# A change to a kernel

A Trainium2 kernel in Tile. Each change is traced through the code before it is run; then its result is given, and at the end why.

## The inputs

From the reference program:

~~~python
D_MODEL = 1024
BATCH = 1
SEQ = 256
DEPTH = 1
MEM_LEN = 256
D_MIX = D_MODEL
D_RWKV = D_MIX // 2
D_CONV = D_MIX - D_RWKV
RWKV_HEAD = 64
RWKV_HEADS = D_RWKV // RWKV_HEAD
CONV_WIDTH = 31
DECAY_LORA = 64
AAA_LORA = 64
MV_LORA = 32
GATE_LORA = 128
XA_HEADS = 4
XA_HEAD_DIM = D_MODEL // XA_HEADS
D_FF = -(-8 * D_MODEL // (3 * 256)) * 256
RMS_EPS = 1e-6
LN_EPS = 1e-5
GN_EPS = 64e-5
DECAY_SCALE = math.exp(-0.5)
N_RWKV_COLS = 3 * D_RWKV + DECAY_LORA + AAA_LORA + GATE_LORA
N_IN_FIRST = 2 * D_CONV + N_RWKV_COLS
N_IN_REST = N_IN_FIRST + MV_LORA
DEPTH_2 = 2
N_MIXERS = 2
N_A_LAYERS = (DEPTH_2 + N_MIXERS - 1) // N_MIXERS
N_B_LAYERS = DEPTH_2 // N_MIXERS
ATTN_HEAD_DIM = 128
ATTN_HEADS = D_MODEL // ATTN_HEAD_DIM
MOBA_BLOCK = 256
MOBA_TOPK = 3
Q_CHUNK = 128
ROPE_THETA = 10000.0
SSM_EXPAND = 2
SSM_D_INNER = SSM_EXPAND * D_MODEL
SSM_HEAD_DIM = 64
SSM_HEADS = SSM_D_INNER // SSM_HEAD_DIM
SSM_GROUPS = 8
SSM_HEADS_PER_GROUP = SSM_HEADS // SSM_GROUPS
def setup_inputs(seed=0):
    out = dict(first_inputs(seed))
    for name, value in second_inputs(seed + 1).items():
        if name != "x":
            out[name + "_2"] = value
    return out
def setup_inputs(seed=0):
    import zlib
    import numpy as np
    out = dict(_drawn_inputs(seed))
    spreads = {}
    factors = {'conv_ln_b': 3.551,
     'k_k': 7.281,
     'lnx_b': 4.956,
     'ffn1_norm_2': 3.38,
     'ffn2_norm_2': 3.835,
     'attn_q_norm_2': 8.0,
     'attn_k_norm_2': 8.0,
     'ssm_conv_b_2': 4.496,
     'ssm_norm_2': 8.103}
    for name, (base, spread) in spreads.items():
        noise = np.random.default_rng([zlib.crc32(name.encode()), seed]).standard_normal(out[name].shape)
        drawn = base * np.exp(spread * noise) if base else spread * noise
        out[name] = __import__('jax').numpy.asarray(drawn.astype(out[name].dtype))
    for name, factor in factors.items():
        out[name] = (out[name] * factor).astype(out[name].dtype)
    return out
~~~

## The kernel

This version passes the check below. Parts that the changes do not touch are left out, as marked.

~~~python
import math
from contextlib import ExitStack
import numpy as np
import concourse.bass as bass
import concourse.tile as tile
from concourse import mybir
F32 = mybir.dt.float32
F32R = mybir.dt.float32r
I32 = mybir.dt.int32
AF = mybir.ActivationFunctionType
ALU = mybir.AluOpType
AX = mybir.AxisListType
PSUM = bass.MemoryType.PSUM
ADD, SUB, MUL, MAX, MIN, POW = ALU.add, ALU.subtract, ALU.mult, ALU.max, ALU.min, ALU.pow
# ... lines 15 to 49 left out
    same = (p // 64) == (f // 64)
# ... lines 51 to 70 left out
def bmid(ap, n):
    return ap.unsqueeze(1).broadcast_to([ap.shape[0], n, ap.shape[1]])
def blast(ap, n):
    s = list(ap.shape)
    return ap.unsqueeze(len(s)).broadcast_to(s + [n])
# ... lines 76 to 79 left out
def _build(ctx, nc, tc, a):
    def mkpool(n, b, **k):
        return ctx.enter_context(tc.tile_pool(name=n, bufs=b, **k))
    cp = mkpool("cp", 1)
    praw = mkpool("praw", 2)
    pw = mkpool("pw", 4)
    p8 = mkpool("p8", 7)
    pr8 = mkpool("pr8", 1)
# ... lines 88 to 91 left out
    psb = mkpool("psb", 4, space=PSUM)
    mixing = ExitStack()
    psa = mixing.enter_context(tc.tile_pool(name="psu", bufs=3, space=PSUM))
    psf = mixing.enter_context(tc.tile_pool(name="psf", bufs=1, space=PSUM))
    V, S, G, PE = nc.vector, nc.scalar, nc.gpsimd, nc.tensor
# ... lines 97 to 106 left out
    def small(n):
        return pt.tile([128, n], F32, name="sm", tag="sm")
    def bank(pool=psb):
        return pool.tile([128, 2, 256], F32, name="bk", tag="bk" if pool is psb else "acc")
# ... lines 111 to 119 left out
    raw0 = praw.tile([128, 2048], F32, name="raw")
# ... lines 121 to 139 left out
    def rw(n, w):
        return row[:, ROW[n] - 512:ROW[n] - 512 + w]
# ... lines 142 to 145 left out
    def unit(src, wide=False, ahead=False, eng=None):
        nunit[0] += 1
        if wide and nunit[0] % 3 == 0:
            r = pr8.tile([128, 2048], F32, name="raw8")
        else:
            r = praw.tile([128, 2048], F32, name="raw")
        nc.sync.dma_start(r, src)
        if ahead:
            h = p8.tile([128, 2048], F32R, name="wh8", tag="s8")
            l = p8.tile([128, 2048], F32R, name="wl8", tag="s8")
            for i in range(2):
                c = slice(i * 1024, i * 1024 + 1024)
                S.copy(h[:, c], r[:, c])
                V.tensor_tensor(l[:, c], r[:, c], f(h[:, c]), SUB)
            return [h[:, 0:1024], h[:, 1024:2048]], [l[:, 0:1024], l[:, 1024:2048]]
        hs, ls = [], []
        for i in range(2):
            c = slice(i * 1024, i * 1024 + 1024)
            h = pw.tile([128, 1024], F32R, name="wh")
            S.copy(h, r[:, c])
            l = pw.tile([128, 1024], F32R, name="wl")
            (eng or V).tensor_tensor(l, r[:, c], f(h), SUB)
            hs.append(h)
            ls.append(l)
        return hs, ls
    class Unit(list):
        def __init__(self, src, ahead=False, eng=None):
            super().__init__(([], []))
            self.src, self.ahead, self.eng, self.n, self.dead = src, ahead, eng or V, 0, set()
        def load(self):
            nunit[0] += 1
            p, n = (pr8, "raw8") if nunit[0] % 3 == 0 else (praw, "raw")
            self.raw = p.tile([128, 2048], F32, name=n)
            nc.sync.dma_start(self.raw, self.src)
        def cast(self):
            c = slice(self.n * 1024, self.n * 1024 + 1024)
            if self.ahead:
                if self.n == 0:
                    self.t = p8.tile([128, 2048], F32R, name="wh8", tag="s8"), p8.tile([128, 2048], F32R, name="wl8", tag="s8")
                h, l = (t[:, c] for t in self.t)
            else:
                h, l = pw.tile([128, 1024], F32R, name="wh"), pw.tile([128, 1024], F32R, name="wl")
            S.copy(h, self.raw[:, c])
            self.eng.tensor_tensor(l, self.raw[:, c], f(h), SUB)
            self[0].append(h)
# ... lines 191 to 206 stand in the diff
            if Plan.ahead:
                return False
            Plan.ahead = 1
        elif not u.ahead:
            if Plan.live == 4:
                return False
            Plan.live += 1
        load_more()
        u.cast()
        if u.n == 2:
            Plan.at += 1
            load_more()
        return True
    def need(u, i):
        while isinstance(u, Unit) and u.n <= i:
            assert feed()
    def done(u, i):
        if isinstance(u, Unit) and i not in u.dead:
            u.dead.add(i)
            if not u.ahead:
                Plan.live -= 1
# ... lines 228 to 236 stand in the diff
        mm(bk[:, m], h[:, sl], xh[:, k], k == 0 and m == 0, False)
        mm(bk[:, m], h[:, sl], xl[:, k], False, False)
        mm(bk[:, m], l[:, sl], xh[:, k], False, k == last)
    def lin_pair(bks, us, xh, xl, k, last=7):
        for u in us:
            need(u, k // 4)
            if k % 4 == 3:
                done(u, k // 4)
        for lo_ in (False, True):
            for bk, (h, l) in zip(bks, us):
                h, l = h[k // 4], l[k // 4]
                for m in range(2):
                    sl = slice(k % 4 * 256 + m * 128, k % 4 * 256 + m * 128 + 128)
                    if lo_:
                        mm(bk[:, m], h[:, sl], xl[:, k], False, k == last)
                    else:
                        mm(bk[:, m], h[:, sl], xh[:, k], k == 0 and m == 0, False)
                        mm(bk[:, m], l[:, sl], xh[:, k], False, False)
    def linF(u, xh, xl, pool=None):
        bk = bank(pool or psb)
        for k in range(8):
            for m in range(2):
# ... lines 259 to 267 stand in the diff
            t = slice(m * 128, m * 128 + 128)
            mm(bk[:, m], xh[:, k, t], h[:, sl], k == 0 and m == 0, False)
            mm(bk[:, m], xl[:, k, t], h[:, sl], False, False)
            mm(bk[:, m], xh[:, k, t], l[:, sl], False, k == 7)
    def new_acc():
        return [bank(psa) for _ in range(4)]
    def flat(bk):
        return bk.rearrange("p a b -> p (a b)")
    def wide_step(bks, us, xh, xl, k, halves=(0, 1)):
        u, i = us[k // 4], k % 4 // 2
        need(u, i)
        if k % 2 and halves[-1]:
            done(u, i)
# ... lines 281 to 283 left out
        for th in halves:
# ... lines 285 to 288 left out
            mm(o, xl[:, k, t], h, False, k == 7)
    def down_part(acc, u, hh, hl, th, o, k, first, last):
        t, c = slice(th * 128, th * 128 + 128), slice(o * 512, o * 512 + 512)
        need(u, k)
        if th and o:
            done(u, k)
        h, l = u[0][k][:, c], u[1][k][:, c]
        bk = flat(acc[2 * th + o])
        mm(bk, hh[:, k, t], h, first and k == 0, False)
        mm(bk, hh[:, k, t], l, False, False)
        mm(bk, hl[:, k, t], h, False, last and k == 1)
# ... lines 300 to 317 stand in the diff
                    down_part(acc, v, hh, hl, th, o, k, False, True)
                fin.done(th, o)
                if th and o == 0 and fin.post is not None:
# ... lines 321 to 328 stand in the diff
        for k in range(2):
            for th in range(2):
                for o in range(2):
                    down_part(acc, u, hh, hl, th, o, k, first, False)
                    n += 1
                    if n % every == 0:
                        yield
    def run(g):
        for _ in g:
            pass
    def split(src, tag="f", hi=None, lo=None):
        hh = s2(tag, F32R) if hi is None else hi
        S.copy(hh, src)
        hl = s2(tag, F32R) if lo is None else lo
        V.tensor_tensor(hl, src, f(hh), SUB)
        return hh, hl
    def colsum(sqs, pool=psb):
        bk = bank(pool)
# ... lines 347 to 357 left out
        bk = bank(pool)
# ... lines 359 to 363 left out
    def sumsq(srcs, tag="n"):
        acc = None
        for j, src in enumerate(srcs):
# ... lines 367 to 372 left out
            acc = sq
    class Pre:
        def __init__(self, gname, gi=0):
            self.sq, self.g = [], (gname, gi)
        def step(self, j, src):
# ... lines 378 to 380 left out
            for m in range(2):
                k = 2 * j + m
                S.mul(self.xh[:, k], src[:, m], pc(gname, gi + k))
                V.scalar_tensor_tensor(self.xl[:, k], src[:, m], pc(gname, gi + k), f(self.xh[:, k]), MUL, SUB)
            sq = s2("n")
            S.activation(sq, src, AF.Square)
            if len(self.sq) == 1 and j < 3:
                G.tensor_tensor(sq, self.sq.pop(), sq, ADD)
            self.sq.append(sq)
        def r(self, pool=psb):
            return rstd(colsum(self.sq, pool), 1.0 / 1024, 1e-6)
    class PreT:
        def __init__(self, gname, gi=0):
            self.g, self.xh, self.ss = (gname, gi), None, small(4)
        def square(self, th, o, src):
            sq = s2("n")
            S.activation(flat(sq), src, AF.Square, accum_out=self.ss[:, 2 * th + o:2 * th + o + 1])
        def turn(self, xt, th, q):
            if self.xh is None:
                self.xh, self.xl = s8(F32R), s8(F32R)
            bk = flat(bank())
            for i in range(4):
                k = 4 * q + i
                PE.transpose(bk[:, i * 128:i * 128 + 128], xt[:, th, k * 128:k * 128 + 128], ident)
# ... lines 405 to 415 stand in the diff
            V.tensor_tensor(v, p[:, :, 0], p[:, :, 1], ADD)
            return rstd(v, 1.0 / 1024, 1e-6)
    class Fin:
        def __init__(self, xt, acc, nxt, post=None):
            self.xt, self.acc, self.nxt = xt, acc, nxt
            self.late = []
            if post is not None:
                self.gb = [flat(pcv.tile([128, 2, 256], F32, name="cv")) for _ in range(2)]
                for o in range(2):
                    nc.sync.dma_start(self.gb[o], a[post][o * 512:o * 512 + 512].partition_broadcast(128))
            self.post = post
# ... lines 427 to 432 stand in the diff
            if th:
                self.late.append(lambda: self.turn(1, o))
        def update(self, th, o):
            xt, c = self.xt, slice(o * 512, o * 512 + 512)
            x, y = xt[:, th, c], flat(self.acc[2 * th + o])
            if self.post is None:
                V.tensor_tensor(x, x, y, ADD)
                if self.nxt is None:
                    nc.sync.dma_start(a["out"][:, th, c], x)
                return
            if o == 0:
                self.ss = small(2)
            sq = s2("n")
            S.activation(flat(sq), y, AF.Square, accum_out=self.ss[:, o:o + 1])
            if o == 0:
                return
# ... lines 449 to 454 stand in the diff
                t = flat(s2())
                V.scalar_tensor_tensor(t, y, r, self.gb[o], MUL, MUL)
                V.tensor_tensor(x, x, t, ADD)
    def quads(xt):
        return [xt[:, 2 * j:2 * j + 2] for j in range(4)]
    def advance(gens):
        for g in list(gens):
            if next(g, "end") == "end":
                gens.remove(g)
    def lockstep(gens, fill=(), later=(), pace=1):
        gens, fill = list(gens), list(fill)
        while gens or fill:
            advance(gens)
            advance(fill)
            for _ in range(pace):
                advance(later)
    def seq(*gens):
        for g in gens:
            yield from g
    def weave(fill, chains):
# ... lines 475 to 486 stand in the diff
                    left.append((s, i, g))
                    continue
                w = next(g, "end")
                if w != "end":
# ... lines 491 to 498 stand in the diff
        for k in range(8):
            if transposed:
                linT_step(out[0], u, xh, xl, k)
            else:
                for m in range(2):
                    lin_step(out[0], u, xh, xl, k, m)
            if k % every == every - 1:
                yield
    def wide(us, out, late=(), halves=False):
        us, late = us(), list(late)
        out.extend((bank(psa), bank(psa)))
        if halves:
            for th in range(2):
                for k in range(8):
                    wide_step(out, us, xh, xl, k, (th,))
                    if k % 2:
                        if late:
                            late.pop(0)()
                        yield
            return
        for k in range(8):
            wide_step(out, us, xh, xl, k)
            yield
    load_consts("id", idt)
    nc.sync.dma_start(pk[:, 16:NPK], a["pk"][:, 16:NPK])
    pre = Pre("g0")
    pre.xh, pre.xl = xh, xl = s8(F32R), s8(F32R)
# ... lines 526 to 544 left out
    pre.sq = [pre.sq[3], pre.sq[1]]
# ... lines 546 to 548 left out
    wz = s2("c").rearrange("p a b -> p (a b)")
# ... lines 550 to 558 left out
    def mix(bk, mu0, tag="f", eng=G):
# ... lines 560 to 585 left out
    y_r = [None, None]
# ... lines 587 to 589 left out
        bk = bank(psa)
# ... lines 591 to 605 left out
        bk = bank(psf)
# ... lines 607 to 619 left out
        bk = bank(psf)
# ... lines 621 to 623 left out
        S.activation(sq, sq, AF.Exp, scale=-0.5)
# ... lines 625 to 639 left out
        bk = bank(psf)
# ... lines 641 to 652 left out
        V.tensor_tensor(bl.rearrange(p3, i=2), bb[:, :, 0:128], ps.rearrange(p3, i=2), MUL)
        G.tensor_tensor(kl.rearrange(p3, i=2), kp[:, :, 0:128], ps.rearrange(p3, i=2), MUL)
# ... lines 655 to 694 left out
    def chain(i):
# ... lines 696 to 710 left out
        bx = q4(bank())
# ... lines 712 to 717 left out
        for lv in range(6):
# ... lines 719 to 726 left out
            bx = q4(bank())
# ... lines 728 to 733 left out
            bx = h4(bank())
# ... lines 735 to 739 left out
            bx = h4(bank())
# ... lines 741 to 745 left out
        bx = q4(bank())
# ... lines 747 to 767 left out
        by = q4(bank())
# ... lines 769 to 795 left out
    hs = pr8.tile([128, 2048], F32, name="raw8")
    hp = hs[:, 0:1144].rearrange("p (i t) -> p i t", i=4)
    y_c = []
    def conv_units():
        G.memset(hp[:, :, 0:30], 0.0)
        held = []
# ... lines 802 to 826 left out
        bk = bank(psf)
# ... lines 828 to 874 left out
    def mem_v_unit(j, u, pool, late):
        mh_, ml_, rbm, rm = kv["x"]
        bk = bank(pool)
        for k in range(8):
            linT_step(bk, u, mh_, ml_, k)
            if k > 5:
                late.pop(0)()
        for h in range(2):
            S.mul(kv["v"][:, h, j * 256:j * 256 + 256], bk[:, h], rm[:, h:h + 1])
    acc = []
    def wout_units():
        acc.extend([bank(psa), bank(psa), bank(psa), bank(psf)])
        for j, y in enumerate([y_r[0], y_c[0]]):
            hl = split(y)
            yield from down_steps(acc, unit(a["wout"][2 - 2 * j]), lambda: hl, j == 0, 1)
    def consts():
        nc.sync.dma_start(wz, a["wz_"])
        load_consts("rw", p8.tile([128, 2048], F32, name="crw", tag="s8"))
# ... lines 893 to 896 left out
    PE_ONLY = {mybir.EngineType.PE}
    fill = [*mixes(0), *conv_units(), *mixes(1), mem_k(), mem_v(), wout_units()]
    with tc.manual_schedule(engines=PE_ONLY):
        weave(fill, [(9, consts()), (28, seq(front(0), back(0))), (24, mem_norm()), (59, chain(0)),
                     (59 + 7, chain(1)), (57, conv_taps()), (93, bonus(0)), (83, seq(front(1), bonus(1))),
                     (96, back(1)), (96 + 7, chain(2)), (96 + 7 + 8, chain(3))])
    km, vmf = kv["k"], kv["v"]
    xt = s8().rearrange("p a b -> p (a b)").rearrange("p (h d) -> p h d", h=2)
# ... lines 905 to 910 stand in the diff
        gu, dn = [g(0)], []
        for c in range(11):
            if c:
                dn.append(d(c - 1))
# ... lines 915 to 950 stand in the diff
        V.scalar_tensor_tensor(mx, mx, -1.0, scale_ap, MUL, MUL)
        P = s2("o")
        sm = small(2)
# ... lines 954 to 960 stand in the diff
        return P
    xh, xl = nxt.xh, nxt.xl
    oh = [None] * 4
    qb = [[] for _ in range(4)]
    r16 = small(2)
    def first_heads():
# ... lines 967 to 973 stand in the diff
    def mem_head(h):
        q = s2("c")
        S.copy(q, qb[h][0])
        yield 1
        bk = bank()
# ... lines 979 to 986 stand in the diff
                PE.transpose(bk[:, m, t * 128:t * 128 + 128], Pn[:, t, m * 128:m * 128 + 128], ident)
        Pt = s2("w")
        S.copy(Pt, bk)
        yield 3
        bk = bank()
        for d in range(2):
            for m in range(2):
                c = h * 256 + d * 128
# ... lines 995 to 1002 stand in the diff
        posf = small(2)
        V.tensor_copy(posf, pos)
# ... lines 1005 to 1009 left out
        def reduce_angle(x, period):
# ... lines 1011 to 1019 left out
            V.tensor_scalar(n, x, float(np.float32(1.0 / period)), MAGIC, MUL, ADD)
            n2 = s1()[:, 0:128]
            V.tensor_scalar(n2, n, MAGIC, None, SUB)
            for c in parts:
                y = s1()[:, 0:128]
# ... lines 1025 to 1035 stand in the diff
        S.activation(sn[:, 0:128], rr, AF.Sin)
        ab = s1()[:, 0:128]
        V.scalar_tensor_tensor(ab, rr, -1.0, rr, MUL, MAX)
# ... lines 1039 to 1047 stand in the diff
            for h in range(2):
                V.tensor_tensor(cg[:, h].rearrange("p (q t) -> p q t", q=2), bmid(sn[:, 128 + h * 64:192 + h * 64], 2), gv, MUL)
                V.tensor_tensor(sg_[:, h].rearrange("p (q t) -> p q t", q=2), bmid(sn[:, h * 64:h * 64 + 64], 2), gv, MUL)
            rope[n] = (cg, sg_)
# ... lines 1052 to 1059 stand in the diff
        late = dict(zip((1, 3) if before.post is None else (5, 7), before.late))
        xh, xl = pre.xh, pre.xl
        r = ru = None
        ts = {}
        last = []
        gu, dn = units
        def evict(c, b, th):
# ... lines 1067 to 1069 left out
            S.activation(t, b[:, 0], AF.Silu, scale=r[:, th:th + 1])
            V.scalar_tensor_tensor(t, b[:, 1], ru[:, th:th + 1], t, MUL, MUL)
        def turned(c):
# ... lines 1073 to 1076 left out
            return split(bk, "f")
        def turned_last(th):
            if not last:
                last.extend((s2("f", F32R), s2("f", F32R)))
# ... lines 1081 to 1085 left out
        for c in range(11):
            us = gu[c]
            b = bank(), bank()
            if c in (0, 10):
                for th in range(2):
# ... lines 1091 to 1099 left out
                    if c == 0 and th == 0:
                        r = pre.r()
                        ru = r
                        if post is None:
                            ru = small(2)
                            V.tensor_scalar(ru, r, 0.5, None, MUL)
                    if c and th:
                        feed()
                        feed()
                    evict(c, b[th], th)
            else:
                for k in range(8):
                    feed()
                    wide_step(b, us, xh, xl, k)
# ... lines 1114 to 1117 left out
            if 0 < c < 10:
                for _ in down_steps(acc, dn[c - 1], lambda: hl, c == 1):
                    feed()
        fin = Fin(xt, acc, nxt, post)
        def last_but_one(th):
# ... lines 1123 to 1135 stand in the diff
    xh, xl = nx.xh, nx.xl
    late_ = list(fin.late)
    def norms():
        r = nx.r()
        r2 = small(2)
        V.tensor_tensor(r2, r, r, MUL)
        norm.extend((r, r2))
# ... lines 1143 to 1148 left out
    def rope_norm(bks, n):
        with tc.high_priority():
            r, r2 = norm
            ss = small(8)
            s4 = ss.rearrange("p (h q) -> p h q", h=2)
            for h, bk in enumerate(bks):
# ... lines 1155 to 1177 left out
        bk = bank()
# ... lines 1179 to 1186 left out
    def pair(j):
# ... lines 1188 to 1190 left out
        yield from rope_norm(qk[j], both)
        qn, kn = both
        yield E0
# ... lines 1194 to 1196 left out
        yield E1
        sms = []
        for e in range(2):
# ... lines 1200 to 1203 left out
            V.tensor_tensor(sm[:, 0:384], bf[:, 0:384], C("cmask"), ADD)
            mx = small(2)
            V.tensor_reduce(mx[:, 0:1], sm[:, 0:128], AX.X, MAX)
            V.tensor_reduce(mx[:, 1:2], sm[:, 128:384], AX.X, MAX)
            V.tensor_scalar(mx, mx, -SC, None, MUL)
# ... lines 1209 to 1220 stand in the diff
                PE.transpose(bf[:, t * 128:t * 128 + 128], sms[e][:, t * 128:t * 128 + 128], ident)
            S.copy(sms[e][:, 0:384], bf[:, 0:384])
            PTs[2 * j + e] = sms[e]
            yield 1
    vb = [[] for _ in range(2)]
    vT = s8().rearrange("p (h c) t -> p h (c t)", h=2)
    def weigh(j):
        if j % 2 == 0:
            for h in range(2):
                S.mul(vT[:, h, j * 256:j * 256 + 512], flat(vb[j // 2][h]), norm[0][:, h:h + 1])
        yield 7 + j % 2 if j // 2 else 3 + j % 2
        bk = bank()
        for e in range(2):
            PT = PTs[2 * j + e]
            c = j * 256 + e * 128
            mm(bk[:, e], vT[:, 0, c:c + 128], PT[:, 0:256], e == 0, False)
# ... lines 1237 to 1257 stand in the diff
    V.tensor_scalar(na, na, -1.0, None, MUL)
    ohr = cp.tile([128, 32], F32R, name="ohr")
    V.tensor_copy(ohr, C("oneh"))
    for t in fin.late:
        t()
    xh, xl = nx.xh, nx.xl
    sv = {}
    bc = [[] for _ in range(8)]
    def first_units():
# ... lines 1267 to 1273 stand in the diff
    def steps():
        r = sv["r"]
# ... lines 1276 to 1283 left out
        sv["rb"] = rb
        yield 2
        bk = bank()
        for k in range(8):
            o = bk[0:32, 0]
            mm(o, dh[:, k], xh[:, k], k == 0, False)
            mm(o, dh[:, k], xl[:, k], False, False)
            mm(o, dl[:, k], xh[:, k], False, k == 7)
        dtF = s1()
        S.copy(dtF[0:32], bk[0:32, 0])
        yield 2
# ... lines 1295 to 1331 stand in the diff
        mm(bk[:, 0, 64:96], C("suf"), adt[:, 0:32], False, True)
        acT = sv["acT"] = cp.tile([128, 64], F32, name="acT")
        S.copy(acT, bk[:, 0, 0:64])
        dec0 = sv["dec0"] = cp.tile([128, 32], F32, name="dec0")
        S.activation(dec0, bk[:, 0, 64:96], AF.Exp)
        eac1 = sv["eac1"] = cp.tile([128, 32], F32, name="eac1")
        S.activation(eac1, bk[:, 0, 32:64], AF.Exp)
        bk = bank()
        for c in range(2):
            mm(bk[0:32, 0, c * 128:c * 128 + 128], adt[:, c * 32:c * 32 + 32], C("cum"), c == 0, True)
        ahl = sv["ahl"] = cp.tile([128, 256], F32R, name="ahl")
# ... lines 1343 to 1346 left out
        dth = cp.tile([128, 64], F32, name="dth")
        V.tensor_scalar(dth, dt, 0.5, None, MUL)
        dhf = sv["dhf"] = cp.tile([128, 32], F32, name="dhf")
        V.tensor_scalar(dhf, rw("d", 32), 0.5, None, MUL)
        rh = sv["rh"] = cp.tile([128, 2], F32, name="rh")
        V.tensor_scalar(rh, r, 0.5, None, MUL)
        rq = sv["rq"] = cp.tile([128, 2], F32, name="rq")
        V.tensor_tensor(rq, rh, rh, MUL)
        V.tensor_scalar(rq, rq, 1.0 / 256, None, MUL)
        sv["dtv"] = dth.rearrange("p (c h) -> p c h", c=2)
    def conv_unit(bk, t0):
        pb = s2raw()[:, 0:518].rearrange("p (m t) -> p m t", m=2)
        G.memset(pb[:, :, 0:3], 0.0)
        V.tensor_tensor(pb[:, :, 3:259], bk, bmid(sv["rb"], 2), MUL)
# ... lines 1361 to 1386 stand in the diff
            for e in range(2):
                hd = 4 * g + 2 * pr + e
                mm(ba[:, e], ohr[:, hd:hd + 1].broadcast_to([128, 128]), ahl, e == 0, True)
            M = s2()
            for e in range(2):
                hd = 4 * g + 2 * pr + e
                for c in range(2):
                    cs = slice(c * 128, c * 128 + 128)
                    S.activation(M[:, e, cs], ba[:, e, cs], AF.Relu, bias=acT[:, c * 32 + hd:c * 32 + hd + 1], scale=-1.0)
# ... lines 1396 to 1403 stand in the diff
        CB = s2("o")
# ... lines 1405 to 1418 stand in the diff
                PE.transpose(bk[:, c, i * 128:i * 128 + 128], xs[:, i, c * 128:c * 128 + 128], ident)
        b4 = bk.rearrange("p c (h d) -> p c h d", h=4)
        xd = s2()
# ... lines 1422 to 1436 stand in the diff
                hd = 2 * pr + e
                for c in range(2):
                    lw = Ms[pr][:, e, c * 128:c * 128 + 128]
# ... lines 1440 to 1442 left out
                    else:
                        byf = by[c].rearrange("p h d -> p (h d)")
# ... lines 1445 to 1451 stand in the diff
        V.tensor_tensor(y4[:, 1], y4[:, 1], xe, ADD)
        V.tensor_tensor(y, y, zs, MUL)
# ... lines 1454 to 1468 stand in the diff
                PE.transpose(bk[:, i, c * 128:c * 128 + 128], y[:, c, i * 128:i * 128 + 128], ident)
        if g < 4:
            hh, hl = (t[:, 2 * g:2 * g + 2] for t in ybig)
        else:
            hh, hl = s2("f", F32R), s2("f", F32R)
        for i in range(2):
# ... lines 1475 to 1494 stand in the diff
    def ta(w):
        n = w.shape[1] // 256
# ... lines 1497 to 1570 left out
~~~

## The check

Each version is built for the chip and then run in the instruction-level simulator with its race detector on. The run must end, and the outputs must be finite and agree with the reference within bounds. A version can fail by a data race, a semaphore race, a deadlock, NaN or inf, wrong values, a read of memory that it has not written, or a refusal by the build. The simulator fills memory that was never written with NaN and refuses most reads of bytes that still belong to an earlier tile. Tile gives a tile its slot at its first write; tiles of one tag take their slots in the order in which the code first writes them, while other ready work may be reordered; a deadlock over slots is found when the kernel is built.

## Change 1, to the kernel above

~~~diff
--- before.py
+++ after.py
@@ -191,16 +191,24 @@
             self[1].append(l)
             self.n += 1
     class Plan:
-        units, at, loaded, live, ahead = [], 0, 0, 0, 0
+        units, at, loaded, live, ahead, on = [], 0, 0, 0, 0, False
     def U(*args, **kw):
         Plan.units.append(Unit(*args, **kw))
         return Plan.units[-1]
+    def started(us):
+        out = []
+        for u in us:
+            out.append(Unit(None))
+            out[-1][:] = u
+            out[-1].n = 2
+        Plan.live, Plan.ahead = 2 * len(us), 0
+        return out
     def load_more():
         while Plan.loaded < min(len(Plan.units), Plan.at + 3):
             Plan.units[Plan.loaded].load()
             Plan.loaded += 1
     def feed():
-        if Plan.at == len(Plan.units):
+        if not Plan.on or Plan.at == len(Plan.units):
             return False
         u = Plan.units[Plan.at]
         if u.ahead and u.n == 0:
@@ -228,9 +236,6 @@
             elif len(u.dead) == 2:
                 Plan.ahead = 0
     def lin_step(bk, u, xh, xl, k, m, last=7):
-        need(u, k // 4)
-        if m and k % 4 == 3:
-            done(u, k // 4)
         h, l = u
         h, l = h[k // 4], l[k // 4]
         sl = slice(k % 4 * 256 + m * 128, k % 4 * 256 + m * 128 + 128)
@@ -259,9 +264,6 @@
                 lin_step(bk, u, xh, xl, k, m)
         return bk
     def linT_step(bk, u, xh, xl, k):
-        need(u, k // 4)
-        if k % 4 == 3:
-            done(u, k // 4)
         h, l = u[0][k // 4], u[1][k // 4]
         sl = slice(k % 4 * 256, k % 4 * 256 + 256)
         for m in range(2):
@@ -300,18 +302,16 @@
     def down_two(acc, u, yu, v, yv, fin):
         for th in range(2):
             hh, hl = yu(th)
-            if th:
-                feed()
             for o in range(2):
+                if not th:
+                    feed()
                 for k in range(2):
                     down_part(acc, u, hh, hl, th, o, k, False, False)
-                if not th:
-                    feed()
-            yield False
             if th and fin.post is None:
                 fin.turn(0, 0)
                 fin.turn(0, 1)
                 feed()
+                fin.squares(0)
             hh, hl = yv(th)
             for o in range(2):
                 for k in range(2):
@@ -321,8 +321,10 @@
                     fin.turn(0, 0)
                     fin.turn(0, 1)
                     feed()
-                yield False
-        feed()
+                    fin.squares(0)
+        if fin.post is None:
+            feed()
+        fin.squares(1)
     def down_steps(acc, u, yf, first, every=2):
         hh, hl = yf()
         n = 0
@@ -405,11 +407,11 @@
             t = slice(th * 128, th * 128 + 128)
             gname, gi = self.g
             with tc.high_priority():
-                for i in range(4):
-                    k, b = 4 * q + i, bk[:, i * 128:i * 128 + 128]
+                ks = [(4 * q + i, bk[:, i * 128:i * 128 + 128]) for i in range(4)]
+                for k, b in ks:
                     S.mul(self.xh[:, k, t], b, pc(gname, gi + k))
+                for k, b in ks:
                     V.scalar_tensor_tensor(self.xl[:, k, t], b, pc(gname, gi + k), f(self.xh[:, k, t]), MUL, SUB)
-            self.square(th, q, xt[:, th, q * 512:q * 512 + 512])
         def r(self):
             v = small(2)
             p = self.ss.rearrange("p (h o) -> p h o", o=2)
@@ -427,6 +429,10 @@
         def turn(self, th, q):
             if self.nxt is not None:
                 self.nxt.turn(self.xt, th, q)
+        def squares(self, th):
+            if self.nxt is not None:
+                for o in range(2):
+                    self.nxt.square(th, o, self.xt[:, th, o * 512:o * 512 + 512])
         def done(self, th, o):
             with tc.high_priority():
                 self.update(th, o)
@@ -449,6 +455,7 @@
             v = small(1)
             V.tensor_tensor(v, self.ss[:, 0:1], self.ss[:, 1:2], ADD)
             r = rstd(v, 1.0 / 1024, 1e-6, n=1)
+            feed()
             for o in range(2):
                 c = slice(o * 512, o * 512 + 512)
                 x, y = xt[:, th, c], flat(self.acc[2 * th + o])
@@ -475,12 +482,10 @@
         due, n = [(s, i, g) for i, (s, g) in enumerate(chains)], 0
         fill = list(fill)
         while due or fill:
-            w = next(fill[0], "end") if fill else False
-            if w == "end":
+            if fill and next(fill[0], "end") == "end":
                 fill.pop(0)
                 if fill:
                     continue
-                w = False
             left = []
             for s, i, g in due:
                 if s > n:
@@ -491,8 +496,6 @@
                     left.append((n + (w or 1), i, g))
             due = left
             n += 1
-            if w is not False:
-                feed()
     def pieces(u, out, transposed=False, every=2):
         u = u()
         out.append(bank(psa))
@@ -905,6 +908,21 @@
     S.dma_start(xt, a["x"])
     order = tc.manual_schedule(engines=PE_ONLY)
     order.__enter__()
+    yc = split(y_c[1])
+    yl = split(y_r[1])
+    u, v = unit(a["wout"][1]), unit(a["wout"][3])
+    um = unit(a["wkv"][7])
+    uq = unit(a["wq"][0]), unit(a["wq"][1])
+    nxt = PreT("g2")
+    fin = Fin(xt, acc, nxt, "g1r")
+    down_two(acc, u, lambda th: yc, v, lambda th: yl, fin)
+    mem_v_unit(3, um, psb, fin.late)
+    mixing.close()
+    psa = mkpool("psa", 4, space=PSUM)
+    def outs_of(n, l, get, acc):
+        acc.extend(new_acc())
+        for g in range(l - 2):
+            yield from down_steps(acc, unit(a[n][g], True), lambda: get[g], g == 0)
     def plan_ffn(wgu, wd, l):
         g = lambda c: (U(a[wgu][l * 22 + 2 * c], ahead=True), U(a[wgu][l * 22 + 2 * c + 1]))
         d = lambda c: U(a[wd][l * 11 + c])
@@ -915,36 +933,23 @@
             if c < 10:
                 gu.append(g(c + 1))
         return gu, dn + [d(10)]
-    uq = [U(a["wq"][i]) for i in range(4)]
-    uo = [U(a["wo"][i]) for i in range(4)]
     uf = [plan_ffn("wgu", "wdn", 0), plan_ffn("f1gu", "f1d", 0)]
-    uqk = [(U(a["wqk"][2 * j], ahead=True), U(a["wqk"][2 * j + 1])) for j in range(4)]
-    uv = [(U(a["wv"][2 * j]), U(a["wv"][2 * j + 1])) for j in range(2)]
-    uao = [U(a["wao"][i]) for i in range(4)]
+    uqk = U(a["wqk"][0], ahead=True), U(a["wqk"][1])
     uf += [plan_ffn("f2gu", "f2d", 0), plan_ffn("f1gu", "f1d", 1)]
-    ubc = [U(a["wxbc"][8 + i], ahead=i == 0, eng=(V, G)[i > 1 and i % 2]) for i in range(8)]
-    uxz = [(U(a["wxbc"][g]), U(a["wz"][g], eng=G)) for g in range(8)]
-    uso = [U(a["wso"][i]) for i in range(8)]
+    ubc = U(a["wxbc"][8], ahead=True), U(a["wxbc"][9])
     uf.append(plan_ffn("f2gu", "f2d", 1))
-    yc = split(y_c[1])
-    yl = split(y_r[1])
-    u, v = unit(a["wout"][1]), unit(a["wout"][3])
-    um = unit(a["wkv"][7])
-    nxt = PreT("g2")
-    fin = Fin(xt, acc, nxt, "g1r")
-    run(down_two(acc, u, lambda th: yc, v, lambda th: yl, fin))
-    mem_v_unit(3, um, psb, fin.late)
-    mixing.close()
-    psa = mkpool("psa", 4, space=PSUM)
-    rest = tc.manual_schedule(engines={mybir.EngineType.Activation, mybir.EngineType.DVE, mybir.EngineType.Pool})
-    rest.__enter__()
-    def outs_of(us, get, fins, nxt, post, acc):
-        acc.extend(new_acc())
-        l = len(us)
-        for g in range(l - 2):
-            yield from down_steps(acc, us[g], lambda: get[g], g == 0)
-        fins.append(Fin(xt, acc, nxt, post))
-        yield from down_two(acc, us[l - 2], lambda th: get[l - 2], us[l - 1], lambda th: get[l - 1], fins[0])
+    IN_ORDER = {mybir.EngineType.Activation, mybir.EngineType.DVE}
+    def stretch(n, l, get, acc, nxt, post, layers):
+        u, v = unit(a[n][l - 2], True), unit(a[n][l - 1], True)
+        with tc.manual_schedule(engines=IN_ORDER):
+            u, v = started((u, v))
+            Plan.on = True
+            fin = Fin(xt, acc, nxt, post)
+            down_two(acc, u, lambda th: get[l - 2], v, lambda th: get[l - 1], fin)
+            for units, nx, po in layers:
+                fin = ffn(units, fin.nxt, fin, nx, po)
+            Plan.on = False
+        return fin
     def softmax_T(bk, scale_ap):
         mx = small(2)
         V.tensor_reduce(mx, bk, AX.X, MAX)
@@ -954,7 +959,6 @@
         for h in range(2):
             S.activation(P[:, h], bk[:, h], AF.Exp, bias=mx[:, h:h + 1], scale=scale_ap[:, h:h + 1],
                          accum_out=sm[:, h:h + 1])
-        yield 1
         V.reciprocal(sm, sm)
         for h in range(2):
             V.tensor_scalar(P[:, h], P[:, h], sm[:, h:h + 1], None, MUL)
@@ -967,7 +971,7 @@
         qb[0].append(bank())
         qb[1].append(bank())
         for k in range(8):
-            lin_pair((qb[0][0], qb[1][0]), uq[:2], xh, xl, k)
+            lin_pair((qb[0][0], qb[1][0]), uq, xh, xl, k)
             if k == 7:
                 V.tensor_scalar(r16, nxt.r(), 1.0 / 16, None, MUL)
             yield
@@ -979,8 +983,8 @@
         for t in range(2):
             for k in range(2):
                 mm(bk[:, t], q[:, k, t * 128:t * 128 + 128], km[:, 2 * h + k], t == 0 and k == 0, k == 1)
-        Pn = yield from softmax_T(bk, r16)
-        yield 1
+        Pn = softmax_T(bk, r16)
+        yield 2
         bk = bank()
         for t in range(2):
             for m in range(2):
@@ -995,8 +999,6 @@
                 mm(bk[:, d], vmf[:, m, c:c + 128], Pt[:, m], d == 0 and m == 0, m == 1)
         oh[h] = split(bk)
     acc = []
-    nxt2 = PreT("g4")
-    fins = []
     rope = {}
     def rope_tables():
         load_consts("at", s2("y").rearrange("p a b -> p (a b)"))
@@ -1025,11 +1027,8 @@
                 V.scalar_tensor_tensor(y, n2, -c, x, MUL, ADD)
                 x = y
             return x
-        yield
         ang = reduce_angle(ang, 2 * math.pi * 4096.0)
-        yield
         ang = reduce_angle(ang, 2 * math.pi)
-        yield
         rr = s1()[:, 0:128]
         V.tensor_scalar(rr, ang, math.pi, -math.pi, MIN, MAX)
         sn = s1("k")
@@ -1039,9 +1038,7 @@
         ab2 = s1()[:, 0:128]
         V.tensor_scalar(ab2, ab, -1.0, math.pi / 2, MUL, ADD)
         S.activation(sn[:, 128:256], ab2, AF.Sin)
-        yield
         for n in ("qn", "kn"):
-            yield
             cg = s1("v").rearrange("p (h t) -> p h t", h=2)
             sg_ = s1("v").rearrange("p (h t) -> p h t", h=2)
             gv = rw(n, 128).rearrange("p (q t) -> p q t", q=2)
@@ -1052,8 +1049,8 @@
         yield
     fill = [first_heads()]
     for h in (2, 3):
-        fill.append(pieces(lambda h=h: uq[h], qb[h]))
-    fill.append(outs_of(uo, oh, fins, nxt2, "g3r", acc))
+        fill.append(pieces(lambda h=h: unit(a["wq"][h], True), qb[h]))
+    fill.append(outs_of("wo", 4, oh, acc))
     weave(fill, [(8, mem_head(0)), (9, mem_head(1)), (11, mem_head(2)), (15, mem_head(3)), (16, rope_tables())])
     def ffn(units, pre, before, nxt, post=None):
         acc = new_acc()
@@ -1123,13 +1120,10 @@
             if th:
                 turned_last(1)
             return hl
-        run(down_two(acc, dn[9], last_but_one, dn[10], lambda th: last, fin))
+        down_two(acc, dn[9], last_but_one, dn[10], lambda th: last, fin)
         return fin
-    pre, fin = nxt2, fins[0]
-    nx = PreT("f1", 0)
-    fin = ffn(uf[0], pre, fin, nx, "g5r")
-    pre, nx = nx, PreT("mx", 0)
-    fin = ffn(uf[1], pre, fin, nx)
+    nx = PreT("mx", 0)
+    fin = stretch("wo", 4, oh, acc, PreT("g4"), "g3r", [(uf[0], PreT("f1", 0), "g5r"), (uf[1], nx, None)])
     xh, xl = nx.xh, nx.xl
     qk = [[] for _ in range(4)]
     norm = []
@@ -1209,12 +1203,11 @@
             su = small(2)
             S.activation(sm[:, 0:128], sm[:, 0:128], AF.Exp, bias=mx[:, 0:1], scale=SC, accum_out=su[:, 0:1])
             S.activation(sm[:, 128:384], sm[:, 128:384], AF.Exp, bias=mx[:, 1:2], scale=SC, accum_out=su[:, 1:2])
-            yield 1
             V.reciprocal(su, su)
             S.mul(sm[:, 0:128], sm[:, 0:128], su[:, 0:1])
             S.mul(sm[:, 128:384], sm[:, 128:384], su[:, 1:2])
             sms.append(sm)
-        yield E2
+            yield E2 if e else 1
         for e in range(2):
             bf = bank().rearrange("p a b -> p (a b)")
             for t in range(3):
@@ -1237,21 +1230,17 @@
             mm(bk[:, e, 128:256], vT[:, 1, c:c + 128], PT[:, 256:384], False, True)
         ao[j] = split(bk, "o")
     ao = [None] * 4
-    acc, fins = [], []
-    nx2 = PreT("f2", 0)
-    fill = [wide(lambda: uqk[0], qk[0], late_, True)]
+    acc = []
+    fill = [wide(lambda: uqk, qk[0], late_, True)]
     for j in range(1, 4):
-        fill.append(wide(lambda j=j: uqk[j], qk[j]))
+        fill.append(wide(lambda j=j: (unit(a["wqk"][2 * j], True, ahead=True), unit(a["wqk"][2 * j + 1], True)), qk[j]))
     for j in range(2):
-        fill.append(wide(lambda j=j: uv[j], vb[j]))
-    fill.append(outs_of(uao, ao, fins, nx2, None, acc))
-    E0, E1, E2 = 7, 2, 4
+        fill.append(wide(lambda j=j: (unit(a["wv"][2 * j], True), unit(a["wv"][2 * j + 1], True)), vb[j]))
+    fill.append(outs_of("wao", 4, ao, acc))
+    E0, E1, E2 = 7, 3, 7
     weave(fill, [(8 * j + 8, pair(j)) for j in range(4)] + [(39 + 8 * (j // 2), weigh(j)) for j in range(4)])
-    pre, fin = nx2, fins[0]
-    nx = PreT("f1", 8)
-    fin = ffn(uf[2], pre, fin, nx)
-    pre, nx = nx, PreT("mx", 8)
-    fin = ffn(uf[3], pre, fin, nx)
+    nx = PreT("mx", 8)
+    fin = stretch("wao", 4, ao, acc, PreT("f2", 0), None, [(uf[2], PreT("f1", 8), None), (uf[3], nx, None)])
     load_consts("ss", s2("y").rearrange("p a b -> p (a b)"))
     na = cp.tile([128, 32], F32, name="na")
     S.activation(na, rw("alog", 32), AF.Exp)
@@ -1267,7 +1256,7 @@
         bc[0].append(bank(psa))
         bc[1].append(bank(psa))
         for k in range(8):
-            lin_pair([b[0] for b in bc[0:2]], ubc[:2], xh, xl, k)
+            lin_pair([b[0] for b in bc[0:2]], ubc, xh, xl, k)
             if k == 7:
                 sv["r"] = nx.r()
             yield
@@ -1295,37 +1284,36 @@
         bk = bank()
         for m in range(2):
             PE.transpose(bk[:, 0, m * 32:m * 32 + 32], dtF[0:32, m * 128:m * 128 + 128], ident[0:32, 0:32])
-        with tc.high_priority():
-            pre = small(64)
-            for m in range(2):
-                V.scalar_tensor_tensor(pre[:, m * 32:m * 32 + 32], bk[:, 0, m * 32:m * 32 + 32], r[:, m:m + 1], rw("dtb", 32), MUL, ADD)
-            ab = small(64)
-            V.scalar_tensor_tensor(ab, pre, -1.0, pre, MUL, MIN)
-            ue = small(64)
-            S.activation(ue, ab, AF.Exp)
-            de = small(64)
-            V.tensor_scalar(de, ue, 2.0, None, ADD)
-            rd = small(64)
-            V.reciprocal(rd, de)
-            ss = small(64)
-            V.tensor_tensor(ss, ue, rd, MUL)
-            s2q = small(64)
-            V.tensor_tensor(s2q, ss, ss, MUL)
+        pre = small(64)
+        for m in range(2):
+            V.scalar_tensor_tensor(pre[:, m * 32:m * 32 + 32], bk[:, 0, m * 32:m * 32 + 32], r[:, m:m + 1], rw("dtb", 32), MUL, ADD)
+        ab = small(64)
+        V.scalar_tensor_tensor(ab, pre, -1.0, pre, MUL, MIN)
+        ue = small(64)
+        S.activation(ue, ab, AF.Exp)
+        de = small(64)
+        V.tensor_scalar(de, ue, 2.0, None, ADD)
+        rd = small(64)
+        V.reciprocal(rd, de)
+        ss = small(64)
+        V.tensor_tensor(ss, ue, rd, MUL)
+        s2q = small(64)
+        V.tensor_tensor(s2q, ss, ss, MUL)
+        acc_p = small(64)
+        V.tensor_scalar(acc_p, s2q, 1.0 / 15, 1.0 / 13, MUL, ADD)
+        for cf in (11, 9, 7, 5, 3, 1):
+            t1 = small(64)
+            V.tensor_tensor(t1, acc_p, s2q, MUL)
             acc_p = small(64)
-            V.tensor_scalar(acc_p, s2q, 1.0 / 15, 1.0 / 13, MUL, ADD)
-            for cf in (11, 9, 7, 5, 3, 1):
-                t1 = small(64)
-                V.tensor_tensor(t1, acc_p, s2q, MUL)
-                acc_p = small(64)
-                V.tensor_scalar(acc_p, t1, 1.0 / cf, None, ADD)
-            t1 = small(64)
-            V.tensor_tensor(t1, acc_p, ss, MUL)
-            t2 = small(64)
-            V.tensor_scalar(t2, pre, 0.0, None, MAX)
-            dt = sv["dt"] = cp.tile([128, 64], F32, name="dt")
-            V.scalar_tensor_tensor(dt, t1, 2.0, t2, MUL, ADD)
-            adt = cp.tile([128, 64], F32, name="adt")
-            V.tensor_tensor(adt.rearrange("p (c h) -> p c h", c=2), dt.rearrange("p (c h) -> p c h", c=2), bmid(na, 2), MUL)
+            V.tensor_scalar(acc_p, t1, 1.0 / cf, None, ADD)
+        t1 = small(64)
+        V.tensor_tensor(t1, acc_p, ss, MUL)
+        t2 = small(64)
+        V.tensor_scalar(t2, pre, 0.0, None, MAX)
+        dt = sv["dt"] = cp.tile([128, 64], F32, name="dt")
+        V.scalar_tensor_tensor(dt, t1, 2.0, t2, MUL, ADD)
+        adt = cp.tile([128, 64], F32, name="adt")
+        V.tensor_tensor(adt.rearrange("p (c h) -> p c h", c=2), dt.rearrange("p (c h) -> p c h", c=2), bmid(na, 2), MUL)
         yield 14
         bk = bank()
         mm(bk[:, 0, 0:64], C("cum"), adt, True, True)
@@ -1361,26 +1349,25 @@
         cur = s2()
         for m in range(2):
             S.activation(cur[:, m], pb[:, m, 0:256], AF.Identity, bias=pc("sb", t0 + m), scale=pc("sw", (t0 + m) * 4))
-        yield 1
-        for j in range(1, 4):
-            for m in range(2):
+            for j in range(1, 4):
                 tap(cur[:, m], pb[:, m, j:j + 256], pc("sw", (t0 + m) * 4 + j))
         return cur
     Bt, Ct = s8(), s8()
     def states(i):
         t = Ct if i // 4 else Bt
         j = i % 4
-        cur = yield from conv_unit(bc[i][0], 16 + 2 * i)
+        S.activation(t[:, 2 * j:2 * j + 2], conv_unit(bc[i][0], 16 + 2 * i), AF.Silu)
         yield 1
-        S.activation(t[:, 2 * j:2 * j + 2], cur, AF.Silu)
     yo = [None] * 8
     ybig = [s8(F32R), s8(F32R)]
     def group(g):
         dec0, eac1, acT, ahl, dhf, rh, rq, dtv = (sv[n] for n in ("dec0", "eac1", "acT", "ahl", "dhf", "rh", "rq", "dtv"))
         hs = slice(4 * g, 4 * g + 4)
-        xs = yield from conv_unit(bx[g][0], 2 * g)
+        xs = conv_unit(bx[g][0], 2 * g)
         th = s2("n")
         S.activation(th, xs, AF.Tanh, scale=0.5)
+        V.scalar_tensor_tensor(xs, th, 1.0, xs, ADD, MUL)
+        yield 1
         Ms = []
         for pr in range(2):
             ba = bank()
@@ -1396,8 +1383,6 @@
             S.activation(M, M, AF.Exp, scale=-1.0)
             Ms.append(M)
             yield 1
-            if pr == 0:
-                V.scalar_tensor_tensor(xs, th, 1.0, xs, ADD, MUL)
         bf = bank().rearrange("p a b -> p (a b)")
         mm(bf[:, 0:256], Bt[:, g, 0:128], Ct[:, g], True, True)
         mm(bf[:, 256:384], Bt[:, g, 128:256], Ct[:, g, 128:256], False, True)
@@ -1405,14 +1390,14 @@
         V.tensor_tensor(CB[:, 0, 0:128], bf[:, 0:128], C("cum"), MUL)
         V.tensor_tensor(CB[:, 0, 128:256], bf[:, 256:384], C("cum"), MUL)
         S.copy(CB[:, 1, 0:128], bf[:, 128:256])
-        yield 1
+        for M in Ms:
+            V.tensor_tensor(M, M, bmid(CB[:, 0], 2), MUL)
+        yield D0
         bz = bzs[g][0]
         zs = s2("c")
         for c in range(2):
             S.activation(zs[:, c], bz[:, c], AF.Tanh, scale=rh[:, c:c + 1])
-        for M in Ms:
-            V.tensor_tensor(M, M, bmid(CB[:, 0], 2), MUL)
-        yield 1
+        V.scalar_tensor_tensor(zs, zs, 1.0, bz, ADD, MUL)
         bk = bank()
         for c in range(2):
             for i in range(2):
@@ -1422,15 +1407,13 @@
         xd4 = xd.rearrange("p c (h d) -> p c h d", h=4)
         y = s2("f")
         y4 = y.rearrange("p c (h d) -> p c h d", h=4)
-        V.scalar_tensor_tensor(zs, zs, 1.0, bz, ADD, MUL)
         for c in range(2):
             V.tensor_tensor(xd4[:, c], b4[:, c], blast(dtv[:, c, hs], 64), MUL)
+            V.tensor_tensor(y4[:, c], b4[:, c], blast(dhf[:, hs], 64), MUL)
         xe = s1("v").rearrange("p (h d) -> p h d", h=4)
         G.tensor_tensor(xe, xd4[:, 0], blast(dec0[:, hs], 64), MUL)
-        for c in range(2):
-            V.tensor_tensor(y4[:, c], b4[:, c], blast(dhf[:, hs], 64), MUL)
         xdf = xd.rearrange("p c d -> p (c d)")
-        yield 2
+        yield D1
         by = [q4(bank()), q4(bank())]
         for pr in range(2):
             for e in range(2):
@@ -1445,7 +1428,6 @@
                         mm(byf[:, hd * 128 - 64:hd * 128 + 64], lw, xdf[:, o - 64:o + 64], False, True)
         bo = bank()
         mm(bo[:, 0], CB[:, 1, 0:128], xe.rearrange("p h d -> p (h d)"), True, True)
-        yield 1
         for c in range(2):
             V.tensor_tensor(y4[:, c], by[c][:, :, 0:64], y4[:, c], ADD)
         V.tensor_tensor(xe, bo[:, 0].rearrange("p (h d) -> p h d", h=4), blast(eac1[:, hs], 64), MUL)
@@ -1454,15 +1436,13 @@
         rs = small(2)
         for c in range(2):
             S.activation(zs[:, c], y[:, c], AF.Square, accum_out=rs[:, c:c + 1])
-        yield 1
         V.tensor_tensor(rs, rs, rq, MUL)
         V.tensor_scalar(rs, rs, 1e-6, None, ADD)
         G.tensor_tensor(rs, rs, mh[:, 0:2], POW)
         G.tensor_tensor(rs, rs, rh, MUL)
-        yield 2
         for c in range(2):
             S.mul(y[:, c], y[:, c], rs[:, c:c + 1])
-        yield 1
+        yield D2
         bk = bank()
         for i in range(2):
             for c in range(2):
@@ -1475,20 +1455,19 @@
             S.mul(hh[:, i], bk[:, i], pc("sn", 2 * g + i))
             V.scalar_tensor_tensor(hl[:, i], bk[:, i], pc("sn", 2 * g + i), f(hh[:, i]), MUL, SUB)
         yo[g] = (hh, hl)
+    D0, D1, D2 = 2, 6, 11
     bx, bzs = [[] for _ in range(8)], [[] for _ in range(8)]
     fill = [first_units()]
     for i in range(2, 8):
-        fill.append(pieces(lambda i=i: ubc[i], bc[i]))
+        fill.append(pieces(lambda i=i: unit(a["wxbc"][8 + i], True, eng=(V, G)[i % 2]), bc[i]))
     for g in range(8):
-        fill.append(pieces(lambda g=g: uxz[g][0], bx[g]))
-        fill.append(pieces(lambda g=g: uxz[g][1], bzs[g], True))
-    acc_, fins = [], []
-    nx2 = PreT("f2", 8)
-    fill.append(outs_of(uso, yo, fins, nx2, None, acc_))
+        fill.append(pieces(lambda g=g: unit(a["wxbc"][g], True), bx[g]))
+        fill.append(pieces(lambda g=g: unit(a["wz"][g], True, eng=G), bzs[g], True))
+    acc_ = []
+    fill.append(outs_of("wso", 8, yo, acc_))
     weave(fill, [(8, steps()), (11, states(0)), (11, states(1))] + [(3 + 4 * i, states(i)) for i in range(2, 8)] +
           [(35 + 8 * g, group(g)) for g in range(8)])
-    ffn(uf[4], nx2, fins[0], None)
-    rest.__exit__(None, None, None)
+    stretch("wso", 8, yo, acc_, PreT("f2", 8), None, [(uf[4], None, None)])
     order.__exit__(None, None, None)
 def lay_out(inp):
     g = {k: np.asarray(v) for k, v in inp.items()}
~~~

### Trace

1. Hunks in order.
 - `Plan` gains `on`. `started` wraps finished units and sets `Plan.live`, `Plan.ahead`. `feed` returns False while `Plan.on` is False.
 - `lin_step` and `linT_step` lose `need`/`done`.
 - `down_two` becomes a plain function with moved feeds and `fin.squares`.
 - `turn` does its four `S.mul` before its four vector operations. The squares leave it for `Fin.squares`.
 - `Fin.update` gains a feed. `weave` stops feeding.
 - The planned units shrink to five FFNs plus `uqk` (2 units) and `ubc` (2 units). All other weights that were planned before come from `unit(...)`, on tags `raw` (2 slots), `raw8` (1), `wh`/`wl` (4 each) and `s8` (7).
 - `outs_of` stops two units early. `stretch` does the last two and the FFNs in manual ACT/DVE order.
 - `softmax_T` becomes a plain function. Yields and operation order move in `pair`, `conv_unit`, `states` and `group`.

2. First `down_two` (`wout`). `u, v` are tuples from `unit`, so `need` and `done` skip them through `isinstance`. Each `feed()` returns False because `Plan.on` is False, and that result is discarded. `fin.post` is `"g1r"`, so the turns of half 0 come in v's th=1, o=0 pass. They are followed by `fin.squares(0)`, after `fin.done(0, 1)` has updated both halves of row 0. `fin.squares(1)` comes after `done(1, 1)`. All four columns of `self.ss` are written before `r()` reads them.

3. `started`. `Unit(None)` is a list of two lists, and `out[-1][:] = u` replaces its contents with `(hs, ls)`. `n = 2` satisfies `need`. `Plan.live = 4` matches four `wh` halves, and `done` in `down_part` lowers it one at a time at th=1, o=1. The account is consistent.

4. Does any path meet `assert feed()` with `Plan.on` False? Only `uqk` (through `wide_step`) and `ubc` (through `lin_pair`) are `Unit`s used outside a stretch, so both must be fully cast inside it. The end of `ffn(uf[1])` has plan order gu[10], dn[9], dn[10], uqk[0], uqk[1].
 - At c=10, th=1, the printed `feed(); feed()` come once gu[10] is dead. With dn[9] live (2 halves), the first casts the second half of dn[10], giving live 4, and the second casts half 0 of uqk[0].
 - `down_two`, th=0: the first feed casts half 1 of uqk[0]; the second meets uqk[1] with live 4 and returns False. uqk[0] is ahead, and gu[10][0] was dead when its half 0 was cast, so `Plan.ahead` was 0.
 - th=1: u dies at o=1 and live becomes 2. The feed after the turns casts uqk[1] half 0, and the closing `if fin.post is None: feed()` casts half 1.
 The counts fit, so the assertion holds on this reading of the partly printed loop.

5. What else do those feeds do? `load_more` runs `while Plan.loaded < min(len(Plan.units), Plan.at + 3)`. The list is built whole at the start: `uf = [.., ..]`, `uqk`, then `uf += [plan_ffn("f2gu", ...), ...]`, `ubc`, `uf.append(...)`. Let uqk[0] have index a. The load at Plan.at = a covers a, a+1 and a+2, and a+2 is already uf[2]'s gu[0][0]. When uqk[1] reaches n = 2, `Plan.at += 1` gives a+2, and `load_more()` loads a+2, a+3 and a+4: gu[0][0], gu[0][1] and gu[1][0] of uf[2].

6. Which slots do these take? `load` picks `raw8` when `nunit % 3 == 0`, else `raw`. Three consecutive counts give one `raw8` and two `raw`, which is every slot of `praw` (2) and `pr8` (1). Their DMA writes stand in the code before `Plan.on = False`.

7. Who reads them, and when? Only `cast` does, through `feed`. gu[0][0] has `ahead=True`, and `Plan.ahead` is still 1 for uqk[0], so it cannot be cast in the first stretch. Afterwards `Plan.on` is False until `stretch("wao", ...)`. All three raw tiles stay unread throughout the attention section.

8. The attention section then runs `unit(a["wqk"][2], True, ahead=True)`. It takes `raw` or `raw8`, both full, and writes it with `nc.sync.dma_start(r, src)`. Its slot must come from one of the three preloaded tiles.

9. Can the scheduler rescue this by moving a later cast of uf[2] forward, since the attention section is not in manual order for ACT or DVE? The first cast, gu[0][0], writes `wh8` of tag `s8`. The wqk[2] unit also writes `wh8`, tag `s8`, earlier in the code, and tiles of one tag are first written in code order. So gu[0][0]'s `wh8` waits for wqk[2]'s `wh8`, which waits for wqk[2]'s raw tile, which waits for a preloaded raw tile to be read. If wqk[2]'s tag is freed by gu[0][1] instead, that cast writes `wh`, behind the `wh` tiles of wqk[3] and later units, which need raw tiles too. gu[1][0] is again `s8`. These casts also sit in the manually ordered stretch, after `down_two` on `wao`, whose operands depend on the attention weights. Every route closes a cycle.

10. Was this preload harmless before the change? There every weight of the attention section was itself a planned `Unit`, so the three raws loaded ahead were always the next three consumed. The change moves the middle weights out of the plan but leaves the plan continuous across the gap. The same thing recurs after `ubc`, with uf[4] preloaded before `unit(a["wxbc"][10], ...)`.

11. Remaining places. The four-`S.mul`-then-four-vector order in `turn` leaves `bk` unwritten, writes distinct slices, and keeps each `S.mul` before the vector operation that reads its `xh` slice. In `conv_unit`, the taps inside the m loop follow that m's activation. In `group`, `xs` is scaled before the transposes that read it, and `M` is multiplied by the printed `CB[:, 0]` after both writes. `zs` is complete before `y * zs`. `pow` stays on GpSimd with SBUF operands. The slot names and shapes are unchanged.

12. Weighing. The arithmetic changes look equivalent. The slot cycle is independent of timing and is met when the kernel is built. The expected result is a deadlock over the `raw`/`raw8` slots, with the first preloaded units of uf[2] holding all three while the attention weights wait. The remaining doubt is whether Tile's scheduling frees a slot in a way the printed lines do not show.

Verdict before the run: it deadlocks (chance of passing: 14 in 100).

### Result

The version deadlocked.

~~~text
DeadlockException: Deadlock detected!
Tile raw8_6444 (needed by I-6445, InstDMACopy from kernel.py::152) is waiting for a slot of tag 'raw8' (without tag= or offset=, a tile's tag is its name) of pool 'pr8' (bufs=1); all of that tag's slots are held by raw8_6251.
Tile raw_6452 (needed by I-6453, InstDMACopy from kernel.py::152) is waiting for a slot of tag 'raw' (without tag= or offset=, a tile's tag is its name) of pool 'praw' (bufs=2); all of that tag's slots are held by raw_6261, raw_6360.
If the tiles on a line above must be live at the same time, raise bufs= for their tag or give some of them another tag.
  line 1545, in kernel: with tile.TileContext(nc) as tc:
~~~

## Trying a fix

Steps 5 to 10 found it: `raw8_6251`, `raw_6261` and `raw_6360` are the preloads from uf[2], while `raw8_6444` and `raw_6452` belong to `unit` at line 152. A repair must end the plan at each stretch's last unit, before `ubc`'s repeat too.

~~~diff
--- before.py
+++ after.py
@@ -936,7 +936,4 @@
     uf = [plan_ffn("wgu", "wdn", 0), plan_ffn("f1gu", "f1d", 0)]
     uqk = U(a["wqk"][0], ahead=True), U(a["wqk"][1])
-    uf += [plan_ffn("f2gu", "f2d", 0), plan_ffn("f1gu", "f1d", 1)]
-    ubc = U(a["wxbc"][8], ahead=True), U(a["wxbc"][9])
-    uf.append(plan_ffn("f2gu", "f2d", 1))
     IN_ORDER = {mybir.EngineType.Activation, mybir.EngineType.DVE}
     def stretch(n, l, get, acc, nxt, post, layers):
@@ -1240,4 +1237,6 @@
     E0, E1, E2 = 7, 3, 7
     weave(fill, [(8 * j + 8, pair(j)) for j in range(4)] + [(39 + 8 * (j // 2), weigh(j)) for j in range(4)])
+    uf += [plan_ffn("f2gu", "f2d", 0), plan_ffn("f1gu", "f1d", 1)]
+    ubc = U(a["wxbc"][8], ahead=True), U(a["wxbc"][9])
     nx = PreT("mx", 8)
     fin = stretch("wao", 4, ao, acc, PreT("f2", 0), None, [(uf[2], PreT("f1", 8), None), (uf[3], nx, None)])
@@ -1468,4 +1467,5 @@
     weave(fill, [(8, steps()), (11, states(0)), (11, states(1))] + [(3 + 4 * i, states(i)) for i in range(2, 8)] +
           [(35 + 8 * g, group(g)) for g in range(8)])
+    uf.append(plan_ffn("f2gu", "f2d", 1))
     stretch("wso", 8, yo, acc_, PreT("f2", 8), None, [(uf[4], None, None)])
     order.__exit__(None, None, None)
~~~

`load_more` now stops at `uqk[1]`, later at `ubc[1]`, so no unread raw tile crosses a gap. The cast counts stay: past either end the next unit was an `ahead` one, refused while `Plan.ahead` was 1. No tile is added. The remaining risk is a second slot cycle, on `s8`, `wh` or the working tags, which the first deadlock hid; the moved yields make that possible, but a pass is more likely. Chance of passing: 75 in 100.

The patched version passed the check.

The pass confirms that planned loads held across the direct loads were the fault. It does not test the hunk for `uf[4]` apart from the one for `uf[2]` and `ubc`, and the patched version was not run on a chip. The patch cures the fault and keeps the direct loads. It gives up only loading the next stretch's first units early. The bound now rests on where the `U` calls stand, and both gaps are covered. Ending the list of units is one way to set it, not the only one as the "must" above has it: a limit in `load_more` at the same units would stop the same loads.

## Why change 1 failed

The rule that decides the case is that a slot goes to its next tile only after the holder's last reader. The lookahead is bounded by `len(Plan.units)`, and `Plan.on` stops `feed` but sets no end to what an earlier `feed` has loaded. Before the change the attention weights were themselves the next planned units, so the lookahead held what was needed next.

On a chip. The build stops while the instructions are being ordered, so no program exists and nothing reaches a chip.

The trace in hindsight. The forecast of a deadlock was right, and by the real cause. Steps 5 to 9 decided it.

Step 5 is false in "`load_more()` loads a+2, a+3 and a+4". The unit a+2 is loaded when `Plan.at` reaches a, a+3 when it reaches a+1, and only a+4 at that last call. The three held tiles are the same.

Step 9 is false in placing the casts of uf[2] "after `down_two` on `wao`". `started` sets `Plan.ahead` to 0, so the first `feed()` in that call, which stands before its first `down_part`, casts the first half of gu[0][0]. The cycle does not need that clause: the `wh8` of gu[0][0] still comes behind the `wh8` of wqk[2] in the order of tag `s8`.

Step 4 rested on partly printed loop lines; the message shows no failed assertion, and the patched version built without one. Step 11's readings of arithmetic were not settled by the failing build; the patched version keeps those lines and passed. The message settles step 12's doubt: no slot was freed. The recurrence after `ubc` in step 10 was not run by itself; the patched version bounds it too.

To carry over. When part of a prefetch plan is replaced by direct loads from the same slots, check where the lookahead stops: count the tiles loaded past the last planned unit of each section, and find their first reader relative to the direct loads.
